# A change to a kernel

A Trainium2 kernel in Tile for eight cores. Each change is traced through the code before it is run; then its result is given, and at the end why.

## The inputs

From the reference program:

~~~python
D_MODEL = 1024
BATCH = 1
SEQ = 256
DEPTH = 2
HEAD_DIM = 64
N_HEADS = D_MODEL // HEAD_DIM
N_HEADS_A = N_HEADS // 2
N_HEADS_B = N_HEADS - N_HEADS_A
WIDTH_A = N_HEADS_A * HEAD_DIM
WIDTH_B = N_HEADS_B * HEAD_DIM
CHUNK = 128
Q_BLOCK = 128
CONV_WIDTH = 3
CONV_DIM = D_MODEL
D_FF = ((8 * D_MODEL // 3 + 127) // 128) * 128
MACARON_WEIGHT = 0.5
N_SUB = 3
N_EVEN = (DEPTH + 1) // 2
N_ODD = DEPTH // 2
EPS = 1e-6
kernel_name = "hybrid_gmlp_stickbreak_shortconv_macaron_adaln"
_drawn_inputs = setup_float32
def setup_float32(seed: int = 0) -> dict:
    key = jax.random.key(0)
    ks = jax.random.split(key, 18)
    f32 = jnp.float32
    D = D_MODEL
    def nrm(k, shape, fan_in):
        return jax.random.normal(k, shape, f32) * (fan_in ** -0.5)
    return {
        "x": jax.random.normal(ks[0], (BATCH, SEQ, D), f32),
        "c": jax.random.normal(ks[1], (BATCH, D), f32),
        "mod_w": nrm(ks[2], (DEPTH, D, 3 * N_SUB * D), D) * 0.5,
        "mod_b": 0.02 * jax.random.normal(ks[3], (DEPTH, 3 * N_SUB * D), f32),
        "norm_g": 1.0 + 0.02 * jax.random.normal(ks[4], (DEPTH, N_SUB, D), f32),
        "ffn_w_gate": nrm(ks[5], (DEPTH, 2, D, D_FF), D),
        "ffn_w_up": nrm(ks[6], (DEPTH, 2, D, D_FF), D),
        "ffn_w_down": nrm(ks[7], (DEPTH, 2, D_FF, D), D_FF),
        "hy_w_in": nrm(ks[8], (N_EVEN, D, 2 * WIDTH_A + 3 * WIDTH_B), D),
        "hy_w_out": nrm(ks[9], (N_EVEN, WIDTH_A + WIDTH_B, D), WIDTH_A + WIDTH_B),
        "gm_vnorm_g": 1.0 + 0.02 * jax.random.normal(ks[10], (N_EVEN, WIDTH_A), f32),
        "gm_w_s": nrm(ks[11], (N_EVEN, N_HEADS_A, CHUNK, CHUNK), CHUNK),
        "gm_b_s": 1.0 + 0.02 * jax.random.normal(ks[12], (N_EVEN, N_HEADS_A, CHUNK), f32),
        "sc_w_in": nrm(ks[13], (N_ODD, D, 3 * CONV_DIM), D),
        "sc_conv_w": nrm(ks[14], (N_ODD, CONV_WIDTH, CONV_DIM), CONV_WIDTH),
        "sc_w_out": nrm(ks[15], (N_ODD, CONV_DIM, D), CONV_DIM),
        "final_norm_g": 1.0 + 0.02 * jax.random.normal(ks[16], (D,), f32),
    }
def setup_float32(seed=0):
    import zlib
    import numpy as np
    out = dict(_drawn_inputs(seed))
    spreads = {}
    factors = {'norm_g': 3.909, 'gm_vnorm_g': 8.0, 'gm_b_s': 8.0, 'final_norm_g': 2.86}
    for name, (base, spread) in spreads.items():
        noise = np.random.default_rng([zlib.crc32(name.encode()), seed]).standard_normal(out[name].shape)
        drawn = base * np.exp(spread * noise) if base else spread * noise
        out[name] = __import__('jax').numpy.asarray(drawn.astype(out[name].dtype))
    for name, factor in factors.items():
        out[name] = (out[name] * factor).astype(out[name].dtype)
    return out
def setup_inputs():
    return {k: jnp.asarray(v).astype(jnp.bfloat16) for k, v in setup_float32(0).items()}
~~~

## The kernel

This version passes the check below.

~~~python
import ml_dtypes
import concourse.bass as bass
from concourse import mybir
AX = ("core_a", "core_b", "hbm")
BF = mybir.dt.bfloat16
F32 = mybir.dt.float32
I32 = mybir.dt.int32
ACTF = mybir.ActivationFunctionType
ALU = mybir.AluOpType
EPS = 1e-6
RT2 = 0.7071067811865476
RC, RB, RD = 0.375520930155361, -3.3344021456118926, 4.997370068788901
def input_shard_spec():
    return {
        "c": (None, AX),
        "mod_w": (None, AX, None),
        "ffn_w_gate": (None, None, None, AX),
        "ffn_w_up": (None, None, None, AX),
        "ffn_w_down": (None, None, AX, None),
        "gm_vnorm_g": (None, AX),
        "gm_w_s": (None, AX, None, None),
        "gm_b_s": (None, AX, None),
        "sc_conv_w": (None, None, AX),
        "sc_w_out": (None, AX, None),
    }
NP = 2
PT = 256 // NP
TO = PT // 8
NE = PT + TO
FF = 352
CH = [(0, 128), (128, 128), (256, 96)]
GROUPS = [list(range(8))]
WARM0 = 22
FREE = 10
LATE = 26
def kernel(tc, ins, outs):
    nc = tc.nc
    with (
        tc.manual_schedule(),
        tc.sbuf_pool(name="w", bufs=1) as wp,
        tc.sbuf_pool(name="work", bufs=2) as sp,
        tc.psum_pool(name="ps", bufs=1) as pp,
    ):
        build(tc, nc, ins, outs, wp, sp, pp)
def build(tc, nc, ins, outs, wp, sp, pp):
    out = outs[0]
    DMA = mybir.DependencyInfo(mybir.DependencyClass.Sync, mybir.DependencyReason.DATA)
    FW = [(wp.tile([128, 8, FF], BF, name=f"wg{n}"), wp.tile([128, 8, FF], BF, name=f"wu{n}"),
           wp.tile([128, 3, 1024], BF, name=f"wd{n}")) for n in range(3)]
    FW.append(FW[0])
    hq = wp.tile([128, 8, 128], BF, name="hq")
    hk = wp.tile([128, 8, 128], BF, name="hk")
    hv = wp.tile([128, 8, 128], BF, name="hv")
    ho = wp.tile([128, 1024], BF, name="ho")
    scw = wp.tile([128, 3, 8, 128], BF, name="scw")
    sco = wp.tile([128, 1024], BF, name="sco")
    wsr = wp.tile([128, 128], BF, name="wsr")
    gcol = wp.tile([128, 1], BF, name="gcol")
    bsr = wp.tile([1, 128], BF, name="bsr")
    idg = wp.tile([128, 192], BF, name="idg")
    cw = wp.tile([128, 3], BF, name="cw")
    vec0 = wp.tile([72, 128], BF, name="vec0")
    vec1 = wp.tile([72, 128], BF, name="vec1")
    vecn = wp.tile([56, 128], BF, name="vecn")
    csb = wp.tile([128, 1], BF, name="csb")
    xs = wp.tile([128, 2, 1024], BF, name="xs")
    xo = wp.tile([TO, NP, 1024], BF, name="xo")
    loads = []
    issued = []
    hold = []
    P = {}
    def dma(o, i):
        d = nc.sync.dma_start(out=o, in_=i)
        gates = [hold.pop()] if hold else []
        if len(issued) >= FREE:
            gates.append(issued[-(3 if len(issued) < LATE else 2)])
        for g in gates:
            tc.add_manual_dep(d.ins, g.ins.name, DMA, reason="pace loads")
        issued.append(d)
        return d
    def need(key):
        while any(k == key for k, _ in loads):
            loads.pop(0)[1]()
    def q(key, f):
        loads.append((key, f))
    modw_tiles = {}
    def load_mod(l, parts):
        for part in parts:
            def f(part=part):
                t = sp.tile([128, 1024], BF, name="modw", bufs=5)
                modw_tiles[l, part] = t
                dma(t[:], ins["mod_w"][l, :, part * 1024:(part + 1) * 1024])
            q(f"m{l}{part}", f)
    def load_gu(n, between=None):
        l, s = divmod(n, 2)
        g, u, _ = FW[n]
        for h in range(2):
            if h and between is not None:
                between(1)
            for nm, t in (("ffn_w_gate", g), ("ffn_w_up", u)):
                q(f"gu{n}", lambda nm=nm, t=t, h=h: dma(
                    t[:, h * 4:(h + 1) * 4, :],
                    ins[nm][l, s, h * 512:(h + 1) * 512, :].rearrange("(k p) f -> p k f", p=128)))
    def load_d(n):
        l, s = divmod(n, 2)
        d = FW[n][2]
        for k in range(2):
            q(f"d{n}", lambda k=k: dma(d[:, k, :], ins["ffn_w_down"][l, s, k * 128:k * 128 + 128, :]))
        q(f"d{n}", lambda: dma(d[0:96, 2, :], ins["ffn_w_down"][l, s, 256:352, :]))
    def load_hy():
        W = ins["hy_w_in"][0, :, :].rearrange("(k p) f -> p k f", p=128)
        for t, c0, base in ((hq, 0, 1024), (hk, 0, 1536), (hq, 64, 0), (hv, 0, 2048), (hv, 64, 512)):
            q("hy", lambda t=t, c0=c0, base=base: dma(t[:, :, c0:c0 + 64], W[:, :, bass.ds(P["id"] * 64 + base, 64)]))
    def load_ho():
        q("ho", lambda: dma(ho[64:128, :], ins["hy_w_out"][0, bass.ds(P["id"] * 64, 64), :]))
        q("ho", lambda: dma(ho[0:64, :], ins["hy_w_out"][0, bass.ds(P["id"] * 64 + 512, 64), :]))
    def load_sc():
        W = ins["sc_w_in"][0, :, :].rearrange("(k p) f -> p k f", p=128)
        for g in (1, 2, 0):
            for h in range(2):
                q("sc", lambda g=g, h=h: dma(scw[:, g, h * 4:h * 4 + 4, :], W[:, h * 4:h * 4 + 4, bass.ds(P["id"] * 128 + g * 1024, 128)]))
        q("sc", lambda: dma(cw[:], ins["sc_conv_w"][0, :, :].rearrange("j p -> p j")))
        q("so", lambda: dma(sco[:], ins["sc_w_out"][0, :, :]))
    def load_x(j):
        q(f"x{j}", lambda: dma(xs[:, j, :], ins["x"][0, j * 128:(j + 1) * 128, :]))
    load_mod(0, [0, 1])
    load_x(0)
    load_gu(0, load_x)
    load_mod(0, [2])
    load_d(0)
    load_mod(0, [3, 4])
    load_hy()
    load_mod(0, [5])
    load_ho()
    load_mod(0, [6, 7, 8])
    load_gu(1)
    load_d(1)
    load_mod(1, range(6))
    load_gu(2)
    load_d(2)
    load_sc()
    load_mod(1, [6, 7, 8])
    load_gu(3)
    load_d(3)
    nc.scalar.dma_start(out=csb[:], in_=ins["c"][0:1, :].rearrange("a p -> p a"))
    nc.scalar.preload_act_table(ACTF.Silu)
    need("x0")
    nc.sync.dma_start(out=vec0[:], in_=ins["mod_b"][0:1, :].rearrange("a (r p) -> (a r) p", p=128))
    nc.sync.dma_start(out=vecn[0:48, :], in_=ins["norm_g"][:, :, :].flatten().rearrange("(r p) -> r p", p=128))
    nc.sync.dma_start(out=vecn[48:56, :], in_=ins["final_norm_g"][:].rearrange("(r p) -> r p", p=128))
    for _ in range(1):
        loads.pop(0)[1]()
    ident = wp.tile([128, 128], BF, name="ident")
    ones = wp.tile([128, 128], BF, name="ones")
    epsr = wp.tile([128, TO], BF, name="epsr")
    maskb = wp.tile([128, 256], F32, name="maskb")
    mincl = wp.tile([128, 128], F32, name="mincl")
    nc.gpsimd.memset(ident[:], 1.0)
    nc.gpsimd.affine_select(out=ident[:], in_=ident[:], compare_op=ALU.is_equal, fill=0.0, base=0,
                            pattern=[[-1, 128]], channel_multiplier=1)
    nc.vector.memset(ones[:], 1.0)
    hi = float(ml_dtypes.bfloat16(1024 * EPS / 128))
    nc.vector.memset(epsr[:], hi)
    nc.vector.memset(epsr[0:1, :], hi + (1024 * EPS - 128 * hi))
    nc.vector.memset(hk[:, :, 64:128], 0.0)
    NS = 6
    hrt = {(i, X): wp.tile([128, 8 + (X == 0), 8, TO], BF, name=f"hr{i}_{X}") for i in range(1, NS) for X in range(NP)}
    h0 = [wp.tile([128, 8, NE if X == 0 else PT], BF, name=f"h0_{X}") for X in range(NP)]
    rrt = {(i, X): wp.tile([128, 8 + (X == 0), TO], F32, name=f"rr{i}_{X}") for i in range(NS) for X in range(NP)}
    arecv = {(i, X): wp.tile([128, 8, 8, TO], BF, name=f"ar{i}_{X}") for i in range(NS) for X in range(NP)}
    MG = [(0, [0, 1]), (0, [2]), (0, [3, 4]), (0, [5]), (0, [6, 7, 8]), (1, [0, 1, 2]), (1, [3, 4, 5]), (1, [6, 7, 8])]
    mrecv = [wp.tile([128, 8, 8 * len(g)], F32, name=f"mr{j}") for j, (_, g) in enumerate(MG)]
    fin = [wp.tile([PT, 1024], BF, name=f"fin{X}") for X in range(NP)]
    finr = [wp.tile([PT, 1], F32, name=f"finr{X}") for X in range(NP)]
    xpt = [pp.tile([128, 8, TO], F32, name=f"xp{X}") for X in range(NP)]
    xp = [t[:] for t in xpt]
    shared = [t[:, 0:8] for t in (*hrt.values(), *(rrt[k] for k in hrt))] + [t[:] for t in (*arecv.values(), *mrecv, *fin, *finr)]
    with tc.collective(replica_groups=GROUPS, shared_outs=shared, sems=len(shared)) as cc:
        sems = list(cc.sems)
        def allgather(dst, src, pat):
            r = sems.pop(0)
            inc = cc.remote_dma_broadcast_einops(dst, src, remote_sem=r, repeat=pat)
            cc.wait_inc(r, inc, acquire=[dst])
        def alltoall(dst, src):
            r = sems.pop(0)
            inc = cc.remote_dma_broadcast_einops(
                dst[:].rearrange("p s k t -> p s (k t)"), src[:].rearrange("p s k t -> p s (k t)"),
                remote_sem=r, rearrange="R p S f -> S p R f")
            cc.wait_inc(r, inc, acquire=[dst[:]])
        def rsq(x, shape, tag, y, col=False):
            a = sp.tile(shape, F32, name=f"rs_a{tag}")
            v = nc.vector
            v.tensor_scalar(out=y.bitcast(I32), in0=x.bitcast(I32), scalar1=-0.5, scalar2=1597463007.0, op0=ALU.mult, op1=ALU.add)
            yield
            if col:
                v.tensor_scalar(out=a[:], in0=y, scalar1=y, scalar2=x, op0=ALU.mult, op1=ALU.mult)
                yield
                v.tensor_scalar(out=a[:], in0=a[:], scalar1=RB, scalar2=a[:], op0=ALU.add, op1=ALU.mult)
                yield
                v.tensor_scalar(out=y, in0=a[:], scalar1=RD, scalar2=y, op0=ALU.add, op1=ALU.mult)
            else:
                v.tensor_tensor(out=a[:], in0=y, in1=y, op=ALU.mult)
                yield
                v.tensor_tensor(out=a[:], in0=a[:], in1=x, op=ALU.mult)
                yield
                v.scalar_tensor_tensor(out=a[:], in0=a[:], scalar=RB, in1=a[:], op0=ALU.add, op1=ALU.mult)
                yield
                tip[0] = v.scalar_tensor_tensor(out=y, in0=a[:], scalar=RD, in1=y, op0=ALU.add, op1=ALU.mult)
        tip = [None]
        def drain(g):
            for _ in g:
                pass
        def steps(g, n):
            for _ in range(n):
                next(g, None)
        M = [wp.tile([128, 72], F32, name=f"M{l}") for l in range(2)]
        GS = [wp.tile([128, 24], F32, name=f"GS{l}") for l in range(2)]
        GT = [wp.tile([128, 24], F32, name=f"GT{l}") for l in range(2)]
        MB = [wp.tile([128, 72], F32, name=f"MB{l}") for l in range(2)]
        NG = wp.tile([128, 56], F32, name="NG")
        cond = wp.tile([128, 1], BF, name="cond")
        nc.scalar.activation(cond[:], csb[:], ACTF.Silu)
        def gtile():
            return pp.tile([128, 3, NE], F32, name="g", tag="g", bufs=5)
        def vec_t(dst, src, n, scale):
            p = pp.tile([128, 128], F32, name="s", tag="s")
            nc.tensor.matmul(p[:, 0:n], src[0:n, :], ident[0:n, 0:n], start=True, stop=True)
            nc.scalar.activation(dst[:, 0:n], p[:, 0:n], ACTF.Copy, scale=scale)
        def mod_send(j, g=False):
            l, parts = MG[j]
            n = 8 * len(parts)
            p = gtile()[:, 0, :] if g else pp.tile([128, 128], F32, name="s", tag="s")[:]
            for a, part in enumerate(parts):
                need(f"m{l}{part}")
                w = modw_tiles[l, part]
                for kt in range(8):
                    m = nc.tensor.matmul(p[:, a * 8 + kt:a * 8 + kt + 1], w[:, kt * 128:(kt + 1) * 128], cond[:], start=True, stop=True)
                    if j == 0 and a == 1 and kt == 2:
                        hold.append(m)
            s = wp.tile([128, n], F32, name=f"ms{j}")
            e = nc.scalar.activation(s[:], p[:, 0:n], ACTF.Copy)
            allgather(mrecv[j][:], s[:], "R p n -> S p R n")
            return e
        def mod_recv(j):
            l, parts = MG[j]
            c0, n = parts[0] * 8, 8 * len(parts)
            t = sp.tile([128, 32], F32, name="modsum")
            nc.vector.tensor_reduce(out=t[:, 0:n], in_=mrecv[j][:].rearrange("p r n -> p n r"), axis=mybir.AxisListType.X, op=ALU.add)
            nc.vector.tensor_tensor(out=M[l][:, c0:c0 + n], in0=t[:, 0:n], in1=MB[l][:, c0:c0 + n], op=ALU.add)
            for part in parts:
                s, kind = divmod(part, 3)
                m = M[l][:, part * 8:(part + 1) * 8]
                i = l * 3 + s
                if kind == 0:
                    if i == 1:
                        nc.vector.tensor_copy(hrt[i, 0][:, 8, :, 0:2], m.unsqueeze(2).to_broadcast([128, 8, 2]))
                    else:
                        nc.vector.tensor_copy(hrt[i, 0][:, 8, :, 0] if i else h0[0][:, :, PT], m)
                elif kind == 1:
                    nc.vector.scalar_tensor_tensor(out=GS[l][:, s * 8:s * 8 + 8], in0=m, scalar=1.0,
                                                   in1=NG[:, i * 8:i * 8 + 8], op0=ALU.add, op1=ALU.mult)
                else:
                    nc.vector.tensor_scalar(out=GT[l][:, s * 8:s * 8 + 8], in0=m, scalar1=(1.0 if s == 1 else 0.5), scalar2=None, op0=ALU.mult)
        def warm(n):
            p = gtile()
            for _ in range(n):
                nc.tensor.matmul(p[:, 0, 0:128], ones[:], ones[:], start=True, stop=True)
        warm(WARM0)
        mod_send(0)
        need("gu0")
        P["id"] = nc.sync.partition_id()
        for j in range(NP):
            dma(xo[:, j, :], ins["x"][0, bass.ds(P["id"] * TO + j * PT, TO), :])
        nc.sync.dma_start(out=gcol[64:128, :], in_=ins["gm_vnorm_g"][0:1, :].rearrange("a p -> p a"))
        nc.sync.dma_start(out=bsr[:], in_=ins["gm_b_s"][0, 0:1, :])
        nc.sync.dma_start(out=vec1[:], in_=ins["mod_b"][1:2, :].rearrange("a (r p) -> (a r) p", p=128))
        need("m02")
        nc.sync.dma_start(out=wsr[:], in_=ins["gm_w_s"][0, 0, :, :])
        need("hy")
        warm(4)
        vec_t(MB[0], vec0, 72, 1.0)
        vec_t(NG, vecn, 56, 32.0 * RC)
        xT = [None] * 4
        sq0 = [sp.tile([128, 8, 128], BF, name=f"sq0{j}", bufs=1) for j in range(2)]
        nc.vector.memset(h0[0][:, :, PT:NE], 0.0)
        nc.vector.memset(rrt[0, 0][:, 8, :], 1.0)
        def xpose(j):
            for hf in range(2):
                xT[j * 2 + hf] = p = pp.tile([128, 4, 128], F32, name="g", tag="g", bufs=5)
                for k4 in range(4):
                    kt = hf * 4 + k4
                    nc.tensor.matmul(p[:, k4, :], xs[:, j, kt * 128:(kt + 1) * 128], ident[:], start=True, stop=True)
            for hf in range(2):
                nc.scalar.activation(sq0[j][:, hf * 4:hf * 4 + 4, :], xT[j * 2 + hf][:], ACTF.Square)
        def scale0(j):
            for hf in range(2):
                g = GS[0][:, hf * 4:hf * 4 + 4].unsqueeze(2).to_broadcast([128, 4, 128])
                nc.vector.tensor_tensor(out=h0[j][:, hf * 4:hf * 4 + 4, 0:128], in0=xT[j * 2 + hf][:], in1=g, op=ALU.mult)
        xpose(0)
        mod_recv(0)
        scale0(0)
        warm(8)
        def stat0(j):
            p = pp.tile([128, 128], F32, name="s", tag="s")[:]
            nc.tensor.matmul(p, ones[:], epsr[:].unsqueeze(1).to_broadcast([128, 8, TO]), start=True, stop=False)
            for kt in range(8):
                nc.tensor.matmul(p, ones[:], sq0[j][:, kt, :], start=False, stop=(kt == 7))
            return rsq(p, [128, 128], "0", rrt[0, j][:, 0:8, :].rearrange("p s t -> p (s t)"))
        drain(stat0(0))
        for i in range(1, NS):
            nc.gpsimd.memset(hrt[i, 0][:, 8, :, :], 0.0)
            nc.gpsimd.memset(rrt[i, 0][:, 8, :], 1.0)
        nc.gpsimd.memset(rrt[1, 0][:, 8, 1:2], RT2)
        nc.gpsimd.memset(maskb[:], 0.0)
        nc.gpsimd.affine_select(out=maskb[:, 128:256], in_=maskb[:, 128:256], compare_op=ALU.is_gt, fill=-30000.0, base=0,
                                pattern=[[-1, 128]], channel_multiplier=1)
        nc.gpsimd.memset(mincl[:], 1.0)
        nc.gpsimd.affine_select(out=mincl[:], in_=mincl[:], compare_op=ALU.is_ge, fill=0.0, base=0,
                                pattern=[[1, 128]], channel_multiplier=-1)
        def ncol(i, X):
            return NE if X == 0 else PT
        def hrhs(i, X, kt):
            return h0[X][:, kt, :] if i == 0 else hrt[i, X][:, :, kt, :]
        def rrow(i, X, a=None):
            r = rrt[i, X][:].rearrange("p s t -> p (s t)")
            return r if a is None else r.unsqueeze(1).to_broadcast([128, a, ncol(i, X)])
        def outproj(i, X, parts, stat=None, early=5):
            l, s = divmod(i, 3)
            snd = sp.tile([128, 8, 8, TO], BF, name="snd", bufs=2)
            nw = iter(())
            np_ = min(len(parts), 3)
            grp = ((0, 3), (3, 3), (6, 2))
            ps = [pp.tile([128, dn, PT], F32, name="g", tag="g", bufs=5) for _, dn in grp]
            def mm(gi, aa):
                d0, dn = grp[gi]
                for k4 in range(dn):
                    for a in aa:
                        w, r = parts[a]
                        nc.tensor.matmul(ps[gi][:, k4, :], w(d0 + k4), r, start=(a == 0 and k4 == 0), stop=(a == np_ - 1),
                                         skip_group_check=True)
            first, last = (range(np_ - 1), range(np_ - 1, np_)) if np_ > 1 else (range(1), None)
            for gi in range(3):
                mm(gi, first)
                if gi == 1 and stat is not None:
                    nw = stat()
            steps(nw, early)
            for gi, (d0, dn) in enumerate(grp):
                if last is not None:
                    mm(gi, last)
                if gi == 0:
                    for k4 in range(dn):
                        nc.scalar.activation(snd[:, :, k4, :], ps[0][:, k4, :].rearrange("p (s t) -> p s t", s=8), ACTF.Copy,
                                             scale=GT[l][:, s * 8 + k4:s * 8 + k4 + 1])
                else:
                    g = GT[l][:, s * 8 + d0:s * 8 + d0 + dn].unsqueeze(1).unsqueeze(3).to_broadcast([128, 8, dn, TO])
                    tip[0] = nc.vector.tensor_tensor(out=snd[:, :, d0:d0 + dn, :], in0=ps[gi][:].rearrange("p k (s t) -> p s k t", s=8),
                                            in1=g, op=ALU.mult)
            alltoall(arecv[i, X], snd)
            drain(nw)
        def red(i, X, nl=1):
            for s in range(8):
                nc.tensor.matmul(xp[X].rearrange("p k t -> p (k t)"), ident[:],
                                 arecv[i, X][:, s, :, :].rearrange("p k t -> p (k t)"),
                                 start=False, stop=(s == 7), skip_group_check=True)
            hb = sp.tile([128, 8, TO], BF, name="hb")
            if i < 5:
                l, s = divmod(i + 1, 3)
                g = GS[l][:, s * 8:s * 8 + 8]
            else:
                g = NG[:, 48:56]
            tip[0] = nc.vector.tensor_tensor(out=hb[:], in0=xp[X], in1=g.unsqueeze(2).to_broadcast([128, 8, TO]), op=ALU.mult)
            sq = sp.tile([128, 8, TO], BF, name="sq")
            e = nc.scalar.activation(sq[:], xp[X], ACTF.Square)
            if i < 5:
                allgather(hrt[i + 1, X][:, 0:8].rearrange("p s k t -> p s (k t)"), hb[:].rearrange("p k t -> p (k t)"),
                          "R p f -> S p R f")
            return sq, hb, e
        def stat(i, X, sq, e, nl=0):
            p = pp.tile([128, 128], F32, name="s", tag="s")
            st = p[:, 0:TO]
            nc.tensor.matmul(st, ones[:], epsr[:], start=True, stop=False)
            for kt in range(8):
                nc.tensor.matmul(st, ones[:], sq[:, kt, :], start=False, stop=(kt == 7))
            y = sp.tile([128, TO], F32, name="rs_y")
            def gen():
                yield from rsq(st, [128, TO], "n", y[:])
                allgather(rrt[i, X][:, 0:8], y[:], "R p t -> S p R t")
            return gen()
        tA = {}
        def ffn_in(n, i, X, hook, mid=None, at=None):
            need(f"gu{n}")
            wg, wu, wd = FW[n]
            act = sp.tile([128, 3, PT], BF, name="act")
            N = ncol(i, X)
            ps = [gtile() for _ in CH]
            ts = [None] * 3
            sgs = [None] * 3
            def mm(c, a, kts, merged):
                c0, cn = CH[c]
                w = (wg, wu)[a]
                for kt in kts:
                    nc.tensor.matmul(ps[c][0:cn, a, 0:N], w[:, kt, c0:c0 + cn], hrhs(i, X, kt),
                                     start=(kt == 0 and not (merged and a)), stop=(kt == 7), skip_group_check=merged)
            def ev1(c):
                cn = CH[c][1]
                ts[c] = t = sp.tile([128, 2, NE], F32, name=f"t{c}_{X}", bufs=1)
                if X == 0:
                    tA[c] = t
                nc.vector.tensor_tensor(out=t[0:cn, :, 0:N], in0=ps[c][0:cn, 0:2, 0:N], in1=rrow(i, X, 2)[0:cn], op=ALU.mult)
                sgs[c] = sp.tile([128, PT], F32, name="sg", bufs=3)
                return nc.scalar.activation(sgs[c][0:cn, :], t[0:cn, 0, 0:PT], ACTF.Silu, bias=tA[c][0:cn, 0, PT:PT + 1])
            def ev2(c):
                cn = CH[c][1]
                nc.vector.scalar_tensor_tensor(out=act[0:cn, c, :], in0=ts[c][0:cn, 1, 0:PT], scalar=tA[c][0:cn, 1, PT:PT + 1],
                                               in1=sgs[c][0:cn, :], op0=ALU.add, op1=ALU.mult)
            first = i == 0 and X == 0
            if first:
                for c in range(3):
                    mm(c, 0, range(4), True)
                mid()
                for a, k in ((1, range(4)), (0, range(4, 8))):
                    for c in range(3):
                        mm(c, a, k, True)
                g = stat0(1)
            for c in range(3):
                if first:
                    mm(c, 1, range(4, 8), True)
                else:
                    mm(c, 0, range(8), False)
                    mm(c, 1, range(8), False)
                e = ev1(c)
                if c == 0:
                    e0 = e
                if c:
                    ev2(c - 1)
                if c == at and not first:
                    mid()
            hook()
            ev2(2)
            if first:
                drain(g)
            need(f"d{n}")
            return [(lambda dt, c=c, cn=cn: wd[0:cn, c, dt * 128:(dt + 1) * 128], act[0:cn, c, :])
                    for c, (c0, cn) in enumerate(CH)] + [e0]
        qT = wp.tile([128, 256], BF, name="qT")
        kT = wp.tile([128, 256], BF, name="kT")
        va = wp.tile([128, 2, 128], BF, name="va")
        wcT = wp.tile([128, 128], BF, name="wcT")
        nc.gpsimd.memset(qT[:], 0.0)
        def hy_prep():
            p = gtile()
            nc.tensor.matmul(p[:, 0, 0:128], wsr[:], ident[:], start=True, stop=True)
            nc.vector.tensor_tensor(out=wcT[:], in0=p[:, 0, 0:128], in1=mincl[:], op=ALU.mult)
            gcf = wp.tile([128, 1], F32, name="gcf")
            nc.gpsimd.memset(idg[:], 0.0)
            nc.gpsimd.tensor_copy(gcf[64:128, :], gcol[64:128, :])
            nc.gpsimd.tensor_copy(idg[:, 0:128], ident[:])
            nc.gpsimd.tensor_scalar(out=idg[64:128, 128:192], in0=ident[64:128, 64:128], scalar1=gcf[64:128, :], scalar2=None, op0=ALU.mult)
        class Hy:
            def __init__(self, i, X):
                self.i, self.X, self.N = i, X, ncol(i, X)
                self.tk = slice(X * 128, X * 128 + 128)
                self.t = sp.tile([128, 3, NE], F32, name=f"th{X}", bufs=1)
                if X == 0:
                    tA["h"] = self.t
                self.b = tA["h"]
                self.nS = X + 1
                self.L = self.nS * 128
            def m(self, j):
                if j == 2:
                    p = self.p2 = gtile()
                else:
                    if j == 0:
                        self.p = gtile()
                    p = self.p
                for kt in range(8):
                    nc.tensor.matmul(p[:, j, 0:self.N], (hq, hk, hv)[j][:, kt, :], hrhs(self.i, self.X, kt), start=(kt == 0), stop=(kt == 7))
            def ev_v(self):
                t, b, N = self.t, self.b, self.N
                nc.vector.tensor_tensor(out=t[:, 2, 0:N], in0=self.p2[:, 2, 0:N], in1=rrow(self.i, self.X), op=ALU.mult)
                self.uv = sp.tile([128, 2, PT], F32, name="uv")
                self.er = sp.tile([128, 2, PT], F32, name="er")
                self.vT = sp.tile([128, PT], BF, name="vT")
                nc.scalar.activation(self.er[64:128, 0, :], t[64:128, 2, 0:PT], ACTF.Erf, scale=RT2, bias=b[64:128, 2, PT + 1:PT + 2])
                nc.gpsimd.tensor_scalar(out=self.uv[64:128, 0, :], in0=t[64:128, 2, 0:PT], scalar1=b[64:128, 2, PT:PT + 1], scalar2=None, op0=ALU.add)
                nc.gpsimd.tensor_scalar(out=self.vT[0:64, :], in0=t[0:64, 2, 0:PT], scalar1=b[0:64, 2, PT:PT + 1], scalar2=None, op0=ALU.add)
            def ev_qk(self):
                t, b, N, X = self.t, self.b, self.N, self.X
                nc.vector.tensor_tensor(out=t[:, 0:2, 0:N], in0=self.p[:, 0:2, 0:N], in1=rrow(self.i, X, 2), op=ALU.mult)
                nc.scalar.activation(kT[:, self.tk], t[:, 1, 0:PT], ACTF.Identity, bias=b[:, 1, PT:PT + 1])
                nc.vector.tensor_scalar(out=qT[0:64, self.tk], in0=t[0:64, 0, 0:PT], scalar1=b[0:64, 0, PT:PT + 1], scalar2=0.125,
                                        op0=ALU.add, op1=ALU.mult)
                nc.gpsimd.tensor_scalar(out=self.uv[64:128, 1, :], in0=t[64:128, 0, 0:PT], scalar1=b[64:128, 0, PT:PT + 1], scalar2=0.5,
                                        op0=ALU.add, op1=ALU.mult)
            def gv(self):
                nc.vector.scalar_tensor_tensor(out=self.vT[64:128, :], in0=self.er[64:128, 0, :], scalar=1.0, in1=self.uv[64:128, 0, :],
                                               op0=ALU.add, op1=ALU.mult)
            def z(self):
                L = self.L
                zz = pp.tile([128, 4, 128], F32, name="g", tag="g", bufs=5)
                z = zz[:].rearrange("p a b -> p (a b)")
                nc.tensor.matmul(z[:, 0:L], qT[:, self.tk], kT[:, 0:L], start=True, stop=True)
                self.zm = sp.tile([128, 256], F32, name="zm")
                nc.vector.tensor_tensor(out=self.zm[:, 0:L], in0=z[:, 0:L], in1=maskb[:, 256 - L:256], op=ALU.add)
                self.an = sp.tile([128, 256], F32, name="an")
                self.sg = sp.tile([128, 256], F32, name="sgz")
                nc.scalar.activation(self.an[:, 0:L], self.zm[:, 0:L], ACTF.Sigmoid, scale=-1.0)
            def sgz(self):
                nc.scalar.activation(self.sg[:, 0:self.L], self.zm[:, 0:self.L], ACTF.Sigmoid)
            def tv(self):
                q = pp.tile([128, 4, 128], F32, name="g", tag="g", bufs=5)
                self.pq = q[:].rearrange("p a b -> p (a b)")
                nc.tensor.matmul(self.pq[:, 0:192], self.vT[:], idg[:], start=True, stop=True)
                self.vss = sp.tile([128, 1], F32, name="vss")
                vj = sp.tile([128, 64], F32, name="vj")
                nc.scalar.activation(vj[:], self.pq[:, 64:128], ACTF.Square, accum_out=self.vss[:])
            def scan(self):
                L, an = self.L, self.an
                pr = sp.tile([128, 256], F32, name="pr")
                nc.gpsimd.memset(pr[:, L - 1:L], 1.0)
                nc.vector.tensor_tensor_scan(out=pr[:, 0:L - 1][:, ::-1], data0=an[:, 1:L][:, ::-1], data1=an[:, 1:L][:, ::-1],
                                             initial=1.0, op0=ALU.mult, op1=ALU.bypass)
                self.pr = pr
            def norm(self):
                v = self.vss
                nc.vector.tensor_scalar(out=v[:], in0=v[:], scalar1=4 * 64 * EPS, scalar2=None, op0=ALU.add)
                self.rv = sp.tile([128, 1], F32, name="rv")
                return rsq(v[:], [128, 1], "v", self.rv[:], col=True)
            def eu(self):
                nc.scalar.activation(self.er[64:128, 1, :], self.t[64:128, 0, 0:PT], ACTF.Erf, scale=RT2, bias=self.b[64:128, 0, PT + 1:PT + 2])
            def wt(self):
                L, nS = self.L, self.nS
                w = sp.tile([128, 256], BF, name="wat")
                nc.vector.tensor_tensor(out=w[:, 0:L], in0=self.pr[:, 0:L], in1=self.sg[:, 0:L], op=ALU.mult)
                pw = pp.tile([128, 4, 128], F32, name="g", tag="g", bufs=5)
                for bk in range(nS):
                    nc.tensor.matmul(pw[:, bk, :], w[:, bk * 128:(bk + 1) * 128], ident[:], start=True, stop=True)
                nc.scalar.activation(va[:, self.X, 0:64], self.pq[:, 0:64], ACTF.Copy)
                self.wT = sp.tile([128, 2, 128], BF, name="wT")
                nc.scalar.activation(self.wT[:, 0:nS, :], pw[:, 0:nS, :], ACTF.Copy)
            def vnorm(self):
                nc.vector.tensor_scalar(out=va[:, self.X, 64:128], in0=self.pq[:, 128:192], scalar1=self.rv[:], scalar2=8.0 * RC,
                                        op0=ALU.mult, op1=ALU.mult)
            def gu(self):
                self.g2 = sp.tile([128, PT], F32, name="g2")
                nc.vector.scalar_tensor_tensor(out=self.g2[64:128, :], in0=self.er[64:128, 1, :], scalar=1.0, in1=self.uv[64:128, 1, :],
                                               op0=ALU.add, op1=ALU.mult)
            def mix(self):
                nS = self.nS
                py = gtile()
                for bk in range(nS):
                    nc.tensor.matmul(py[0:64, 1, 0:128], va[:, bk, 0:64], self.wT[:, bk, :], start=(bk == 0), stop=(bk == nS - 1))
                self.y = sp.tile([128, 128], BF, name="ymix")
                nc.scalar.activation(self.y[0:64, :], py[0:64, 1, 0:128], ACTF.Copy)
                self.pm = pm = gtile()
                nc.tensor.matmul(pm[:, 2, 0:128], ones[0:1, :], bsr[:], start=True, stop=False)
                nc.tensor.matmul(pm[:, 2, 0:128], va[:, self.X, :], wcT[:], start=False, stop=True)
            def out(self):
                nc.vector.tensor_tensor(out=self.y[64:128, :], in0=self.pm[64:128, 2, 0:128], in1=self.g2[64:128, :], op=ALU.mult)
                y = self.y
                return [(lambda dt: ho[:, dt * 128:(dt + 1) * 128], y[:])]
        cx = wp.tile([128, 258], BF, name="cx")
        nc.gpsimd.memset(cx[:, 0:2], 0.0)
        cdg = wp.tile([128, 3, 128], BF, name="cdg")
        def sc_prep():
            need("sc")
            cwf = sp.tile([128, 3], F32, name="cwf")
            nc.gpsimd.tensor_copy(cwf[:], cw[:])
            for j in range(3):
                nc.gpsimd.tensor_scalar(out=cdg[:, j, :], in0=ident[:], scalar1=cwf[:, j:j + 1], scalar2=None, op0=ALU.mult)
        def sc_in(i, X, hook):
            N = ncol(i, X)
            p = gtile()
            p2 = gtile()
            t = sp.tile([128, 3, NE], F32, name=f"th{X}", bufs=1)
            if X == 0:
                tA["s"] = t
            b = tA["s"]
            for j, g in enumerate((1, 2, 0)):
                for kt in range(8):
                    nc.tensor.matmul((p2 if j == 2 else p)[:, j, 0:N], scw[:, g, kt, :], hrhs(i, X, kt), start=(kt == 0), stop=(kt == 7))
            nc.vector.tensor_tensor(out=t[:, 0:2, 0:N], in0=p[:, 0:2, 0:N], in1=rrow(i, X, 2), op=ALU.mult)
            cs = sp.tile([128, PT], F32, name="cs")
            nc.scalar.activation(cs[:], t[:, 0, 0:PT], ACTF.Identity, bias=b[:, 0, PT:PT + 1])
            nc.vector.tensor_tensor(out=t[:, 2, 0:N], in0=p2[:, 2, 0:N], in1=rrow(i, X), op=ALU.mult)
            o = 2 + X * PT
            nc.vector.scalar_tensor_tensor(out=cx[:, o:o + PT], in0=t[:, 1, 0:PT], scalar=b[:, 1, PT:PT + 1], in1=cs[:], op0=ALU.add, op1=ALU.mult)
            hook()
            pc = gtile()
            for j in range(3):
                nc.tensor.matmul(pc[:, 0, 0:PT], cdg[:, j, :], cx[:, o - 2 + j:o - 2 + j + PT], start=(j == 0), stop=(j == 2))
            y = sp.tile([128, PT], BF, name="ymix")
            nc.vector.scalar_tensor_tensor(out=y[:], in0=t[:, 2, 0:PT], scalar=b[:, 2, PT:PT + 1], in1=pc[:, 0, 0:PT], op0=ALU.add, op1=ALU.mult)
            need("so")
            return [(lambda dt: sco[:, dt * 128:(dt + 1) * 128], y[:])]
        def inproj(i, X, hook, **kw):
            if i in (0, 2, 3, 5):
                return ffn_in({0: 0, 2: 1, 3: 2, 5: 3}[i], i, X, hook, **kw)
            return sc_in(i, X, hook)
        def final(X, sq, hb):
            p0 = pp.tile([128, 128], F32, name="s", tag="s")
            st = p0[0:TO, 0:1]
            nc.tensor.matmul(st, epsr[:], ones[:, 0:1], start=True, stop=False)
            for kt in range(8):
                nc.tensor.matmul(st, sq[:, kt, :], ones[:, 0:1], start=False, stop=(kt == 7))
            fs = sp.tile([TO, 1024], BF, name="fs")
            ps = []
            for hf in range(2):
                p = pp.tile([128, 4, 128], F32, name="g", tag="g", bufs=5)
                for k4 in range(4):
                    nc.tensor.matmul(p[0:TO, k4, :], hb[:, hf * 4 + k4, :], ident[:], start=True, stop=True)
                ps.append(p)
            nc.scalar.activation(fs[:, 0:512], ps[0][0:TO, :, :].rearrange("p a b -> p (a b)"), ACTF.Copy)
            nc.vector.tensor_copy(fs[:, 512:1024], ps[1][0:TO, :, :].rearrange("p a b -> p (a b)"))
            allgather(fin[X][:], fs[:], "R t f -> S (R t) f")
            y = sp.tile([TO, 1], F32, name="rs_yf")
            drain(rsq(st, [TO, 1], "f", y[:], col=True))
            allgather(finr[X][:], y[:], "R t o -> S (R t) o")
            fo = xs[:, X, :]
            def recv():
                nc.vector.tensor_scalar(out=fo, in0=fin[X][:], scalar1=finr[X][:], scalar2=None, op0=ALU.mult)
                nc.sync.dma_start(out=out[0, X * PT:(X + 1) * PT, :], in_=fo)
            return recv
        def nohook():
            return None
        def first():
            xpose(1)
            scale0(1)
        def own():
            for X in range(NP):
                for kt in range(8):
                    nc.tensor.matmul(xp[X][:, kt, :], xo[:, X, kt * 128:(kt + 1) * 128], ident[0:TO, 0:TO],
                                     start=(kt == 0), stop=True, skip_group_check=True)
        pa = inproj(0, 0, own, mid=first)
        mod_send(1)
        need("hy")
        pb = inproj(0, 1, lambda: mod_send(2), mid=lambda: mod_recv(1), at=0)
        outproj(0, 0, pa)
        mod_recv(2)
        outproj(0, 1, pb)
        nc.scalar.preload_act_table_set("sigmoid_and_others")
        R = [None, None]
        warm(14)
        R[0] = red(0, 0)
        hold.append(tip[0])
        need("m05")
        warm(8)
        drain(stat(1, 0, R[0][0], R[0][2]))
        hold.append(tip[0])
        need("ho")
        hy_prep()
        warm(6)
        R[1] = red(0, 1)
        A, B = Hy(1, 0), Hy(1, 1)
        A.m(2)
        n = stat(1, 1, R[1][0], R[1][2])
        A.m(0)
        A.m(1)
        drain(n)
        hold.append(tip[0])
        need("gu1")
        mod_send(3)
        A.ev_v()
        A.ev_qk()
        A.gv()
        A.z()
        A.tv()
        A.sgz()
        B.m(2)
        A.eu()
        A.scan()
        n = A.norm()
        steps(n, 2)
        B.m(0)
        A.wt()
        drain(n)
        A.vnorm()
        A.gu()
        B.m(1)
        B.ev_v()
        A.mix()
        mod_send(4)
        yA = A.out()
        mod_recv(3)
        B.ev_qk()
        B.gv()
        B.z()
        B.tv()
        outproj(1, 0, yA)
        hold.append(tip[0])
        need("d1")
        B.sgz()
        B.eu()
        B.scan()
        n = B.norm()
        steps(n, 2)
        B.wt()
        drain(n)
        B.vnorm()
        mod_recv(4)
        R[0] = red(1, 0)
        B.gu()
        B.mix()
        yB = B.out()
        nc.scalar.preload_act_table(ACTF.Silu)
        outproj(1, 1, yB, lambda: stat(2, 0, R[0][0], R[0][2]), 0)
        need("so")
        warm(14)
        for i in range(2, 6):
            def hookB():
                if i > 2:
                    R[1] = red(i - 1, 1)
                if i == 2:
                    vec_t(MB[1], vec1, 72, 1.0)
                    mod_send(5, True)
                    mod_send(6, True)
                    need("d3")
                if i == 4:
                    mod_send(7, True)
                    warm(14)
            def redB():
                R[1] = red(1, 1)
            def stB():
                return stat(i, 1, R[1][0], R[1][2])
            def hookA():
                R[0] = red(i, 0)
                if i == 4:
                    warm(14)
            pa = inproj(i, 0, hookB, **({"mid": redB, "at": 1} if i == 2 else {}))
            outproj(i, 0, pa, stB)
            if i in (2, 3, 4):
                mod_recv(i + 3)
            if i == 3:
                sc_prep()
            pb = inproj(i, 1, hookA)
            outproj(i, 1, pb, (lambda: stat(i + 1, 0, R[0][0], R[0][2])) if i < 5 else None)
            if i == 4:
                warm(10)
            if i == 5:
                fA = final(0, R[0][0], R[0][1])
        sq, hb, _ = red(5, 1)
        fB = final(1, sq, hb)
        fA()
        fB()
~~~

## The check

Each version is built for the chip and then run in the instruction-level simulator with its race detector on. The run must end, and the outputs must be finite and agree with the reference within bounds. A version can fail by a data race, a semaphore race, a deadlock, NaN or inf, wrong values, a read of memory that it has not written, or a refusal by the build. The simulator fills memory that was never written with NaN and refuses most reads of bytes that still belong to an earlier tile. Tile gives a tile its slot at its first write; tiles of one tag take their slots in the order in which the code first writes them, while other ready work may be reordered; a deadlock over slots is found when the kernel is built.

## Change 1, to the kernel above

~~~diff
--- before.py
+++ after.py
@@ -134,8 +134,9 @@
     load_ho()
     load_mod(0, [6, 7, 8])
     load_gu(1)
+    load_mod(1, [0, 1, 2])
     load_d(1)
-    load_mod(1, range(6))
+    load_mod(1, [3, 4, 5])
     load_gu(2)
     load_d(2)
     load_sc()
@@ -244,23 +245,36 @@
         def mod_recv(j):
             l, parts = MG[j]
             c0, n = parts[0] * 8, 8 * len(parts)
+            v = nc.vector if j < 3 else nc.gpsimd
             t = sp.tile([128, 32], F32, name="modsum")
-            nc.vector.tensor_reduce(out=t[:, 0:n], in_=mrecv[j][:].rearrange("p r n -> p n r"), axis=mybir.AxisListType.X, op=ALU.add)
-            nc.vector.tensor_tensor(out=M[l][:, c0:c0 + n], in0=t[:, 0:n], in1=MB[l][:, c0:c0 + n], op=ALU.add)
+            m0 = M[l][:, c0:c0 + n]
+            if j < 3:
+                v.tensor_reduce(out=t[:, 0:n], in_=mrecv[j][:].rearrange("p r n -> p n r"), axis=mybir.AxisListType.X, op=ALU.add)
+                v.tensor_tensor(out=m0, in0=t[:, 0:n], in1=MB[l][:, c0:c0 + n], op=ALU.add)
+            else:
+                r = mrecv[j]
+                v.tensor_tensor(out=r[:, 0:4], in0=r[:, 0:4], in1=r[:, 4:8], op=ALU.add)
+                v.tensor_tensor(out=r[:, 0:2], in0=r[:, 0:2], in1=r[:, 2:4], op=ALU.add)
+                v.tensor_tensor(out=r[:, 0], in0=r[:, 0], in1=MB[l][:, c0:c0 + n], op=ALU.add)
+                v.tensor_tensor(out=m0, in0=r[:, 0], in1=r[:, 1], op=ALU.add)
             for part in parts:
                 s, kind = divmod(part, 3)
                 m = M[l][:, part * 8:(part + 1) * 8]
                 i = l * 3 + s
                 if kind == 0:
                     if i == 1:
-                        nc.vector.tensor_copy(hrt[i, 0][:, 8, :, 0:2], m.unsqueeze(2).to_broadcast([128, 8, 2]))
+                        v.tensor_copy(hrt[i, 0][:, 8, :, 0:2], m.unsqueeze(2).to_broadcast([128, 8, 2]))
                     else:
-                        nc.vector.tensor_copy(hrt[i, 0][:, 8, :, 0] if i else h0[0][:, :, PT], m)
+                        v.tensor_copy(hrt[i, 0][:, 8, :, 0] if i else h0[0][:, :, PT], m)
                 elif kind == 1:
-                    nc.vector.scalar_tensor_tensor(out=GS[l][:, s * 8:s * 8 + 8], in0=m, scalar=1.0,
-                                                   in1=NG[:, i * 8:i * 8 + 8], op0=ALU.add, op1=ALU.mult)
+                    g, ng = GS[l][:, s * 8:s * 8 + 8], NG[:, i * 8:i * 8 + 8]
+                    if j < 3:
+                        v.scalar_tensor_tensor(out=g, in0=m, scalar=1.0, in1=ng, op0=ALU.add, op1=ALU.mult)
+                    else:
+                        v.tensor_tensor(out=g, in0=m, in1=ng, op=ALU.mult)
+                        v.tensor_tensor(out=g, in0=g, in1=ng, op=ALU.add)
                 else:
-                    nc.vector.tensor_scalar(out=GT[l][:, s * 8:s * 8 + 8], in0=m, scalar1=(1.0 if s == 1 else 0.5), scalar2=None, op0=ALU.mult)
+                    v.tensor_scalar(out=GT[l][:, s * 8:s * 8 + 8], in0=m, scalar1=(1.0 if s == 1 else 0.5), scalar2=None, op0=ALU.mult)
         def warm(n):
             p = gtile()
             for _ in range(n):
@@ -324,7 +338,7 @@
         def rrow(i, X, a=None):
             r = rrt[i, X][:].rearrange("p s t -> p (s t)")
             return r if a is None else r.unsqueeze(1).to_broadcast([128, a, ncol(i, X)])
-        def outproj(i, X, parts, stat=None, early=5):
+        def outproj(i, X, parts, stat=None, split=False):
             l, s = divmod(i, 3)
             snd = sp.tile([128, 8, 8, TO], BF, name="snd", bufs=2)
             nw = iter(())
@@ -338,15 +352,8 @@
                         w, r = parts[a]
                         nc.tensor.matmul(ps[gi][:, k4, :], w(d0 + k4), r, start=(a == 0 and k4 == 0), stop=(a == np_ - 1),
                                          skip_group_check=True)
-            first, last = (range(np_ - 1), range(np_ - 1, np_)) if np_ > 1 else (range(1), None)
-            for gi in range(3):
-                mm(gi, first)
-                if gi == 1 and stat is not None:
-                    nw = stat()
-            steps(nw, early)
-            for gi, (d0, dn) in enumerate(grp):
-                if last is not None:
-                    mm(gi, last)
+            def evac(gi):
+                d0, dn = grp[gi]
                 if gi == 0:
                     for k4 in range(dn):
                         nc.scalar.activation(snd[:, :, k4, :], ps[0][:, k4, :].rearrange("p (s t) -> p s t", s=8), ACTF.Copy,
@@ -354,7 +361,23 @@
                 else:
                     g = GT[l][:, s * 8 + d0:s * 8 + d0 + dn].unsqueeze(1).unsqueeze(3).to_broadcast([128, 8, dn, TO])
                     tip[0] = nc.vector.tensor_tensor(out=snd[:, :, d0:d0 + dn, :], in0=ps[gi][:].rearrange("p k (s t) -> p s k t", s=8),
-                                            in1=g, op=ALU.mult)
+                                                     in1=g, op=ALU.mult)
+            if np_ == 1:
+                for gi in range(3):
+                    mm(gi, range(1))
+                def rest():
+                    for gi in range(3):
+                        evac(gi)
+                    alltoall(arecv[i, X], snd)
+                return rest if split else rest()
+            for gi in range(3):
+                mm(gi, range(np_ - 1))
+                if gi == 1 and stat is not None:
+                    nw = stat()
+            steps(nw, 5)
+            for gi in range(3):
+                mm(gi, range(np_ - 1, np_))
+                evac(gi)
             alltoall(arecv[i, X], snd)
             drain(nw)
         def red(i, X, nl=1):
@@ -447,15 +470,15 @@
         va = wp.tile([128, 2, 128], BF, name="va")
         wcT = wp.tile([128, 128], BF, name="wcT")
         nc.gpsimd.memset(qT[:], 0.0)
+        gcf = wp.tile([128, 1], F32, name="gcf")
+        nc.gpsimd.memset(idg[:], 0.0)
+        nc.gpsimd.tensor_copy(idg[:, 0:128], ident[:])
+        nc.gpsimd.tensor_copy(gcf[64:128, :], gcol[64:128, :])
+        nc.gpsimd.tensor_scalar(out=idg[64:128, 128:192], in0=ident[64:128, 64:128], scalar1=gcf[64:128, :], scalar2=None, op0=ALU.mult)
         def hy_prep():
             p = gtile()
             nc.tensor.matmul(p[:, 0, 0:128], wsr[:], ident[:], start=True, stop=True)
             nc.vector.tensor_tensor(out=wcT[:], in0=p[:, 0, 0:128], in1=mincl[:], op=ALU.mult)
-            gcf = wp.tile([128, 1], F32, name="gcf")
-            nc.gpsimd.memset(idg[:], 0.0)
-            nc.gpsimd.tensor_copy(gcf[64:128, :], gcol[64:128, :])
-            nc.gpsimd.tensor_copy(idg[:, 0:128], ident[:])
-            nc.gpsimd.tensor_scalar(out=idg[64:128, 128:192], in0=ident[64:128, 64:128], scalar1=gcf[64:128, :], scalar2=None, op0=ALU.mult)
         class Hy:
             def __init__(self, i, X):
                 self.i, self.X, self.N = i, X, ncol(i, X)
@@ -478,22 +501,21 @@
             def ev_v(self):
                 t, b, N = self.t, self.b, self.N
                 nc.vector.tensor_tensor(out=t[:, 2, 0:N], in0=self.p2[:, 2, 0:N], in1=rrow(self.i, self.X), op=ALU.mult)
-                self.uv = sp.tile([128, 2, PT], F32, name="uv")
+                self.uv = sp.tile([128, PT], F32, name="uv")
                 self.er = sp.tile([128, 2, PT], F32, name="er")
                 self.vT = sp.tile([128, PT], BF, name="vT")
                 nc.scalar.activation(self.er[64:128, 0, :], t[64:128, 2, 0:PT], ACTF.Erf, scale=RT2, bias=b[64:128, 2, PT + 1:PT + 2])
-                nc.gpsimd.tensor_scalar(out=self.uv[64:128, 0, :], in0=t[64:128, 2, 0:PT], scalar1=b[64:128, 2, PT:PT + 1], scalar2=None, op0=ALU.add)
-                nc.gpsimd.tensor_scalar(out=self.vT[0:64, :], in0=t[0:64, 2, 0:PT], scalar1=b[0:64, 2, PT:PT + 1], scalar2=None, op0=ALU.add)
+                nc.scalar.activation(self.vT[:], t[:, 2, 0:PT], ACTF.Identity, bias=b[:, 2, PT:PT + 1])
             def ev_qk(self):
                 t, b, N, X = self.t, self.b, self.N, self.X
                 nc.vector.tensor_tensor(out=t[:, 0:2, 0:N], in0=self.p[:, 0:2, 0:N], in1=rrow(self.i, X, 2), op=ALU.mult)
                 nc.scalar.activation(kT[:, self.tk], t[:, 1, 0:PT], ACTF.Identity, bias=b[:, 1, PT:PT + 1])
                 nc.vector.tensor_scalar(out=qT[0:64, self.tk], in0=t[0:64, 0, 0:PT], scalar1=b[0:64, 0, PT:PT + 1], scalar2=0.125,
                                         op0=ALU.add, op1=ALU.mult)
-                nc.gpsimd.tensor_scalar(out=self.uv[64:128, 1, :], in0=t[64:128, 0, 0:PT], scalar1=b[64:128, 0, PT:PT + 1], scalar2=0.5,
+                nc.gpsimd.tensor_scalar(out=self.uv[64:128, :], in0=t[64:128, 0, 0:PT], scalar1=b[64:128, 0, PT:PT + 1], scalar2=0.5,
                                         op0=ALU.add, op1=ALU.mult)
             def gv(self):
-                nc.vector.scalar_tensor_tensor(out=self.vT[64:128, :], in0=self.er[64:128, 0, :], scalar=1.0, in1=self.uv[64:128, 0, :],
+                nc.vector.scalar_tensor_tensor(out=self.vT[64:128, :], in0=self.er[64:128, 0, :], scalar=1.0, in1=self.vT[64:128, :],
                                                op0=ALU.add, op1=ALU.mult)
             def z(self):
                 L = self.L
@@ -543,7 +565,7 @@
                                         op0=ALU.mult, op1=ALU.mult)
             def gu(self):
                 self.g2 = sp.tile([128, PT], F32, name="g2")
-                nc.vector.scalar_tensor_tensor(out=self.g2[64:128, :], in0=self.er[64:128, 1, :], scalar=1.0, in1=self.uv[64:128, 1, :],
+                nc.vector.scalar_tensor_tensor(out=self.g2[64:128, :], in0=self.er[64:128, 1, :], scalar=1.0, in1=self.uv[64:128, :],
                                                op0=ALU.add, op1=ALU.mult)
             def mix(self):
                 nS = self.nS
@@ -632,7 +654,7 @@
                     nc.tensor.matmul(xp[X][:, kt, :], xo[:, X, kt * 128:(kt + 1) * 128], ident[0:TO, 0:TO],
                                      start=(kt == 0), stop=True, skip_group_check=True)
         pa = inproj(0, 0, own, mid=first)
-        mod_send(1)
+        mod_send(1, True)
         need("hy")
         pb = inproj(0, 1, lambda: mod_send(2), mid=lambda: mod_recv(1), at=0)
         outproj(0, 0, pa)
@@ -649,6 +671,7 @@
         hold.append(tip[0])
         need("ho")
         hy_prep()
+        vec_t(MB[1], vec1, 72, 1.0)
         warm(6)
         R[1] = red(0, 1)
         A, B = Hy(1, 0), Hy(1, 1)
@@ -656,44 +679,46 @@
         n = stat(1, 1, R[1][0], R[1][2])
         A.m(0)
         A.m(1)
-        drain(n)
-        hold.append(tip[0])
-        need("gu1")
         mod_send(3)
         A.ev_v()
         A.ev_qk()
         A.gv()
+        steps(n, 3)
         A.z()
         A.tv()
         A.sgz()
+        drain(n)
+        hold.append(tip[0])
+        need("gu1")
+        need("m12")
         B.m(2)
         A.eu()
         A.scan()
         n = A.norm()
-        steps(n, 2)
+        steps(n, 1)
         B.m(0)
+        B.m(1)
         A.wt()
         drain(n)
         A.vnorm()
+        mod_recv(3)
         A.gu()
-        B.m(1)
+        A.mix()
+        yA = A.out()
         B.ev_v()
-        A.mix()
-        mod_send(4)
-        yA = A.out()
-        mod_recv(3)
         B.ev_qk()
         B.gv()
+        ev = outproj(1, 0, yA, split=True)
+        mod_send(4)
         B.z()
         B.tv()
-        outproj(1, 0, yA)
+        ev()
         hold.append(tip[0])
-        need("d1")
         B.sgz()
         B.eu()
         B.scan()
         n = B.norm()
-        steps(n, 2)
+        steps(n, 1)
         B.wt()
         drain(n)
         B.vnorm()
@@ -702,18 +727,20 @@
         B.gu()
         B.mix()
         yB = B.out()
+        n = stat(2, 0, R[0][0], R[0][2])
         nc.scalar.preload_act_table(ACTF.Silu)
-        outproj(1, 1, yB, lambda: stat(2, 0, R[0][0], R[0][2]), 0)
-        need("so")
+        ev = outproj(1, 1, yB, split=True)
+        drain(n)
+        hold.append(tip[0])
+        need("d1")
+        ev()
         warm(14)
         for i in range(2, 6):
             def hookB():
                 if i > 2:
                     R[1] = red(i - 1, 1)
                 if i == 2:
-                    vec_t(MB[1], vec1, 72, 1.0)
                     mod_send(5, True)
-                    mod_send(6, True)
                     need("d3")
                 if i == 4:
                     mod_send(7, True)
@@ -724,6 +751,8 @@
                 return stat(i, 1, R[1][0], R[1][2])
             def hookA():
                 R[0] = red(i, 0)
+                if i == 2:
+                    mod_send(6, True)
                 if i == 4:
                     warm(14)
             pa = inproj(i, 0, hookB, **({"mid": redB, "at": 1} if i == 2 else {}))
~~~

### Trace

1. The diff, hunk by hunk.
 - Load queue: m10, m11, m12 move ahead of d1. Touches tag `modw` (bufs=5).
 - `mod_recv`: j>=3 runs on GpSimd, folding `mrecv[j]` in place into `M`, `GS`, `GT`, `hrt[i,0][:,8]`.
 - `outproj`: `early` is dropped and `split` returns the evacuation as a closure. Touches tag `g` (5 slots) and `snd`.
 - `idg`/`gcf` setup moves from `hy_prep` to before it.
 - `ev_v`/`ev_qk`/`gv`/`gu`: `uv` shrinks to [128,PT]; `vT` is written whole by ScalarE and updated in place.
 - `mod_send(1, True)` takes tag `g`; `vec_t(MB[1], ...)` moves up to tag `s`.
 - Hybrid section: `drain(n)` of `stat(1,1)` moves below `mod_send(3)`, `ev_v`, `ev_qk`, `gv`; other calls are reordered.
 - Tail: `stat(2,0)` is drained between the halves of a split `outproj`; `need("so")` is dropped.
 - Loop: `mod_send(6, True)` moves to `hookA` at i=2.

2. Load order. The `modw` tiles are m00..m08 = 0..8, m10 = 9, m11 = 10, m12 = 11. With 5 slots, m12 follows tile 6 (m06), whose reader `mod_send(4)` comes later in code than `need("m12")`. Does the sync queue block something that `mod_send(4)` needs? m06..m08 precede gu1 and are issued by `need("gu1")`; hy and ho are earlier still. The next sync loads, d1, are used only at i=2. The queue merely waits.

3. Later loads. `need("d3")` in `hookB` issues m13..m15, gu2, d2, sc, so, m16..m18, gu3, d3. m15 (14) follows m10 (9), read by `mod_send(5)` just before. m18 (17) follows m13 (12), read by `mod_send(6)` in `hookA`. Reaching `hookA` needs gu1 and d1, both issued before that point, and m13..m15 precede m18 on the queue. No cycle. `so` and `gu2` are still covered by that same `need`.

4. `mod_recv` on GpSimd. All operands (`mrecv`, `MB`, `NG`, `M`, `GS`, `GT`, `hrt[i,0]`) are in SBUF, and the Trainium skill's PSUM page forbids only PSUM to that engine. Fold arithmetic: rows 0..3 += 4..7, rows 0..1 += 2..3, row 0 += MB, then row 0 + row 1: the 8-row sum plus bias. `m*ng + ng` equals `(1+m)*ng`. The [128,4,n] adds have disjoint inputs. MB[0] is written early; MB[1] is written after `hy_prep`, before `mod_recv(5)`. Sound.

5. `idg`: `gcol[64:128]` is loaded after `need("gu0")`, before the moved code; `ident` and the zero fill precede their uses. `vT`: Identity with bias on 128 partitions gives v+b in both halves, then `gv` multiplies 64:128 by `er+1`. It matches the old formula except for a bf16 rounding of v before the product, which is small.

6. Split `outproj` and tag `g`. First writes run B.p2, B.p, A pw, py, pm, then ps0, ps1, ps2, B zz, B q. B.p2 is last read in `ev_v`, B.p in `ev_qk`, pw in `wt`, py in `mix`, pm in `out`. Each of these readers is emitted before the writes of ps0. Five live tiles fit in five slots. `snd` is allocated first and written in `rest`; two buffers suffice.

7. Tag `s`. `pp` has bufs=1, and this tag has no override, so there is one slot. New order:
 `n = stat(1, 1, ...)` → `A.m(0)`, `A.m(1)` → `mod_send(3)` → `A.ev_v()`, `A.ev_qk()`, `A.gv()` → `steps(n, 3)`.
 `stat` allocates `p = pp.tile(..., tag="s")` and emits its matmuls at once, but `gen()` is lazy: the readers of `st` are emitted only on stepping. `rsq` with col=False reads x in operation 1 (bitcast) and operation 3 (`in1=x`), so the third of `steps(n, 3)` is the last reader.
 `mod_send(3)` has g=False, hence also `tag="s"`. Its matmuls need the single slot, released only after that third VectorE operation.

8. Can VectorE reach that operation? Ahead of it in VectorE's written order stands `gv`: `in0=self.er[64:128, 0, :]`, which waits for the ScalarE `Erf` of `ev_v`. On ScalarE, `mod_send(3)` emitted `e = nc.scalar.activation(s[:], p[:, 0:n], ACTF.Copy)` before that `Erf`. The copy waits for the `mod_send(3)` matmuls on TensorE.
 The chain: TensorE mod3 matmul → slot of the stat tile → VectorE rsq operation 3 → `gv` → ScalarE `Erf` → ScalarE copy of mod3 → TensorE mod3 matmul. It is closed.

9. Could an edge be absent? The kernel opens `tc.manual_schedule()`, so written order per engine is taken to hold; the Trainium skill's PSUM page states that ScalarE and VectorE queues are strict FIFO, so the chip does not break it. Had Tile hoisted the `Erf` and the Identity of `ev_v` over the copy, the cycle would open; the name of the mode speaks against that. Previously `drain(n)` came before `mod_send(3)`, so the slot was freed with no `gv` in between. Could the second buffer be another bank? Banks: xp 2, g 5, s 1 = 8, all in use.

10. Remaining `s` users. `vec_t(MB[1])` follows the drained `stat(1,0)`, and its own ScalarE reader is immediate. `mod_send(4)` uses `s` after `stat(1,1)` is drained. `stat(2,0)` is stepped before any further `s` tile. `mod_send(6, True)` uses `g` after all three `ev1` reads. The extra `hold` entries gate d1 on VectorE operations that do not depend on d1. These are all clean.

11. Weighing: arithmetic, operand legality and load order hold up. The one fault is the single `s` slot, held by an undrained `stat(1,1)` while `mod_send(3)` wants it, with `gv` and the ScalarE order closing the ring. It does not depend on timing under written order. The forecast is a deadlock over the slot, most likely reported at build.

Verdict before the run: it deadlocks (chance of passing: 8 in 100).

### Result

The version deadlocked.

~~~text
concourse.bass_interp.DeadlockException: Deadlock detected!
Tile s_797 (needed by I-798, InstMatmult from kernel.py::238) is waiting for a slot of tag 's' (without tag= or offset=, a tile's tag is its name) of pool 'ps' (bufs=1); all of that tag's slots are held by s_769.
If the tiles on a line above must be live at the same time, raise bufs= for their tag or give some of them another tag.
Core 0, ins I-799, InstMatmult from kernel.py::238 deadlocked waiting for instruction I-798, InstMatmult from kernel.py::238 to start in instruction I-799
Core 0, ins I-800, InstMatmult from kernel.py::238 deadlocked waiting for instruction I-798, InstMatmult from kernel.py::238 to start in instruction I-800
Core 0, ins I-802, InstMatmult from kernel.py::238 deadlocked waiting for instruction I-799, InstMatmult from kernels/tile_own_b
~~~

## Trying a fix

Steps 7 and 8 found this ring: s_797, needed by I-798 at line 238, is the tile of `mod_send(3)`, and s_769 is the undrained `stat(1, 1)` tile. A repair must give the send another slot; tag `g` leaves the delayed `rsq` where the change put it.

~~~diff
--- before.py
+++ after.py
@@ -680,5 +680,5 @@
         A.m(0)
         A.m(1)
-        mod_send(3)
+        mod_send(3, True)
         A.ev_v()
         A.ev_qk()
~~~

The send's matmuls no longer wait for the third `rsq` operation, so `Erf`, `gv` and `rsq` can follow. One more `g` tile joins five slots, but its ScalarE copy is emitted before `A.z()`, and at `A.mix()` only B's two projections, `pw`, `py` and `pm` are live. No later `s` tile meets an undrained `stat`. What remains is a fault hidden behind the first, in the GpSimd folds or the moved loads, which look sound. Chance of passing: 85 in 100.

The patched version read memory that it had not written, or went out of bounds.

~~~text
concourse.bass_interp.WorkerFailure: Worker process crashed during simulation: 1 (exit code 1), 6 (exit code 1)
Worker 1 raised RuntimeError: Attempt to read data for sbuf tensor rr4_1_174 (id: 60) accessed memory that's uninitialized
(The other workers' errors are in this exception's `raised`, and on stderr.)
~~~

### A second try, on top of the first

The slot deadlock is gone; the run now reaches a fault that it hid. rr4_1 is `rrt[4, 1]`, read by `rrow(4, 1)` in `sc_in(4, 1)`. Its only writer is the gather in `stat(4, 1)`, passed as `stB` to `outproj(4, 0, pa, stB)`. `sc_in` returns one part, so `np_ == 1`, and the change's new branch returns through `rest()` before the line `nw = stat()`. The statistic is never computed or sent. Workers 1 and 6 are the ones that raised. `stat(5, 0)`, passed to `outproj(4, 1)`, is lost likewise, leaving `rrt[5, 0]` without its gathered rows. A repair can call `stat` in the one-part branch and finish its generator. Doing it there covers both calls and keeps `split`; the calls without `stat` get an empty iterator.

~~~diff
--- before.py
+++ after.py
@@ -366,8 +366,12 @@
                 for gi in range(3):
                     mm(gi, range(1))
+                    if gi == 1 and stat is not None:
+                        nw = stat()
+                steps(nw, 5)
                 def rest():
                     for gi in range(3):
                         evac(gi)
                     alltoall(arecv[i, X], snd)
+                    drain(nw)
                 return rest if split else rest()
             for gi in range(3):
~~~

Both lost statistics return in the order of the version before the change: matmuls of the second group, `stat`, the third group, five steps, evacuation. Five steps pass the four yields and emit the gather, so the `s` slot is free before its next user. The two split calls pass no `stat` and stay as they are. Semaphores suffice: 44 transfers against 46. The remaining risk is a race or wrong value that appears only past step 4 of the loop. Chance of passing: 89 in 100.

The patched version passed the check.

The passing run bears out both patches together; neither was run on a chip. They cure the slot ring and the lost statistics and give up no part of the change; the send takes a `g` slot. No run tested the call for `rrt[5, 0]` alone. "44 transfers against 46" is wrong: `shared` holds 44 buffers, so there are 44 semaphores. "A repair must give the send another slot" is too strict: by the code, three steps of the generator before `mod_send(3)` would free the `s` slot as well, but that would take back part of the delay.

## Why change 1 failed

The rule, from the code and the message: `pp` has `bufs=1` and tag `s` no override, so a second `s` tile waits for the first one's last reader. Before the change, `drain(n)` emitted that reader ahead of `mod_send(3)`.

The second rule, from the code and the second run: a statistic passed as a callback exists only if the branch taken calls it, and a generator sends only if it is run to its end. Before the change, `outproj` called `stat` for one part as for several and drained `nw` at its end.

On a chip. The build stops while the instructions are being ordered, so no program exists and nothing reaches a chip.

The trace in hindsight. The forecast of the trace was right. Steps 7 and 8 decided it: one `s` slot, a lazy reader, and `gv` behind the copy.

Step 11 is false in "The one fault". The run after the first try showed another, in `rrt[4, 1]`; by the code `rrt[5, 0]` had it too, though no run without the second patch reached that read. The patched version mends both in the `np_ == 1` branch.

Step 9 rested on a guess that `tc.manual_schedule()` keeps written order; the deadlock agrees with it.

To carry over. When a change delays the draining of a generator that holds a tile, and the tag has no other free slot, check every tile of that tag first written in between, and follow the engine order ahead of the generator's last read. When a branch gains an early return, check that callbacks passed to it are still called, and that the generators they return are run to their end.
